# A change to a kernel

A Trainium2 kernel in raw Bass. Each change is traced through the code before it is run; then its result is given, and at the end why.

## The inputs

From the reference program:

~~~python
D_MODEL = 1024
BATCH = 1
SEQ = 256
DEPTH = 1
HEAD_DIM = 64
MOBA_HEADS = 8
SB_HEADS = 8
MOBA_WIDTH = MOBA_HEADS * HEAD_DIM
SB_WIDTH = SB_HEADS * HEAD_DIM
MOBA_BLOCK = 256
MOBA_TOPK = 3
MOBA_Q_CHUNK = 16
SB_Q_BLOCK = 128
MEM_TOKENS = 256
X_HEADS = 4
X_HEAD_DIM = 128
X_WIDTH = X_HEADS * X_HEAD_DIM
D_FF = 4 * D_MODEL
IN_COLS = 3 * MOBA_WIDTH + 3 * SB_WIDTH + 2 * D_MODEL
RMS_EPS = 1e-6
NEG = -1e30
kernel_name = "hybrid_moba_stickbreak_gated_block"
_drawn_inputs = setup_inputs
def setup_inputs(seed: int = 0) -> dict:
    key = jax.random.key(seed)
    ks = jax.random.split(key, 20)
    def w(k, shape, fan_in):
        return jax.random.normal(k, shape, jnp.float32) * (fan_in ** -0.5)
    def gain(k, shape):
        return 1.0 + 0.02 * jax.random.normal(k, shape, jnp.float32)
    L = DEPTH
    return {
        "x": jax.random.normal(ks[0], (BATCH, SEQ, D_MODEL), jnp.float32),
        "mem": jax.random.normal(ks[1], (BATCH, MEM_TOKENS, D_MODEL), jnp.float32),
        "g_mix": gain(ks[2], (L, D_MODEL)),
        "w_in": w(ks[3], (L, D_MODEL, IN_COLS), D_MODEL),
        "w_br_moba": w(ks[4], (L, MOBA_WIDTH, D_MODEL), MOBA_WIDTH),
        "w_br_sb": w(ks[5], (L, SB_WIDTH, D_MODEL), SB_WIDTH),
        "w_out": w(ks[6], (L, D_MODEL, D_MODEL), D_MODEL),
        "g_cross": gain(ks[7], (L, D_MODEL)),
        "g_mem": gain(ks[8], (L, D_MODEL)),
        "w_xq": w(ks[9], (L, D_MODEL, X_WIDTH), D_MODEL),
        "w_xkv": w(ks[10], (L, D_MODEL, 2 * X_WIDTH), D_MODEL),
        "w_xo": w(ks[11], (L, X_WIDTH, D_MODEL), X_WIDTH),
        "g_mlp": gain(ks[12], (L, D_MODEL)),
        "w_up": w(ks[13], (L, D_MODEL, D_FF), D_MODEL),
        "w_down": w(ks[14], (L, D_FF, D_MODEL), D_FF),
        "g_final": gain(ks[15], (D_MODEL,)),
    }
def setup_inputs(seed=0):
    import zlib
    import numpy as np
    out = dict(_drawn_inputs(seed))
    spreads = {}
    factors = {'g_mix': 5.273, 'g_cross': 8.0, 'g_mem': 8.0, 'g_mlp': 9.989, 'g_final': 8.056}
    for name, (base, spread) in spreads.items():
        noise = np.random.default_rng([zlib.crc32(name.encode()), seed]).standard_normal(out[name].shape)
        drawn = base * np.exp(spread * noise) if base else spread * noise
        out[name] = __import__('jax').numpy.asarray(drawn.astype(out[name].dtype))
    for name, factor in factors.items():
        out[name] = (out[name] * factor).astype(out[name].dtype)
    return out
~~~

## The kernel

This version passes the check below. Parts that the changes do not touch are left out, as marked.

~~~python
import concourse.bass as bass
from concourse import mybir
from contextlib import ExitStack
P = 128
def weight_chunks(width, xw, d, ff):
    qkv, at = 3 * width, {}
    cols = [("w_in", 0, 8, base + 256 * j, 256) for base in (0, qkv) for j in range(4)]
    cols += [("w_in", 4 * j, 4, base, 512) for base in (2 * width, qkv + 2 * width) for j in range(2)]
    at["gate"] = len(cols)
    cols += [("w_in", 0, 8, 2 * qkv + 256 * j, 256) for j in range(2 * d // 256)]
    mem_k = [("w_xkv", 0, 8, 256 * j, 256) for j in range(2)]
    mem_v = [("w_xkv", 4 * j, 4, xw, 512) for j in range(2)]
# ... lines 13 to 31 left out
def hybrid_layer(nc, x, xT, mem, memT, gains, g_final, weights, ff, out):
# ... lines 33 to 35 left out
    SEQ, D = x.shape[1], x.shape[2]
    TOK = SEQ // P
    KT = D // P
    HEADS, DH = 8, 64
    WIDTH = HEADS * DH
    XH, XDH = 4, 128
    XW = XH * XDH
    RING, RAW = 4, 6
    CH = 2048
    PAIRS = ff // (2 * P)
    EPS, NEG = 1e-6, -1e30
    assert (SEQ, TOK, KT) == (256, 2, 8)
    chunks, at_chunk = weight_chunks(WIDTH, XW, D, ff)
    GATE0, BR0, OUT0, XQ0, XO0, UP0 = (at_chunk[n] for n in ("gate", "branch", "out", "xq", "xo", "up"))
# ... lines 50 to 62 left out
    ctx = ExitStack()
    with ctx:
        at = [(nc.sbuf_base + 31) // 32 * 32]
        def place(name, shape, dt=fp32, over=None):
            size = 4
            for s in shape[1:]:
                size *= s
            offset = at[0] if over is None else over
            t = nc.alloc_sbuf_tensor_at(name, shape, dt, offset=offset)
            if over is None:
                at[0] += (size + 31) // 32 * 32
            return t, offset
        def sb(name, shape, dt=fp32, over=None):
            return place(name, shape, dt, over)[0]
        def sem(name):
            return ctx.enter_context(nc.semaphore(name))
        raw, o = place("raw", [P, RAW, CH])
        w_lo = sb("w_lo", [P, RAW, CH], f32r, over=o)
        w_hi = sb("w_hi", [P, RING, CH], f32r)
        res = sb("res", [P, TOK, D])
        hT_hi = sb("hT_hi", [P, KT, SEQ], f32r)
        hT_lo = sb("hT_lo", [P, KT, SEQ], f32r)
        mT_hi = sb("mT_hi", [P, KT, SEQ], f32r)
        mT_lo = sb("mT_lo", [P, KT, SEQ], f32r)
        qkT, o = place("qkT", [P, 16, SEQ])
        zeros = sb("zeros", [P, P], over=o)
        xT_raw = sb("xT_raw", [P, KT, SEQ], over=o + 8192)
        mixT_hi = sb("mixT_hi", [P, KT, SEQ], f32r, over=o)
        mixT_lo = sb("mixT_lo", [P, KT, SEQ], f32r, over=o + 8192)
        xqT = sb("xqT", [P, XH, SEQ], over=o)
        v_tok, o = place("v_tok", [P, TOK, 2 * WIDTH])
        mkT = sb("mkT", [P, XH, SEQ], over=o)
        mv_tok = sb("mv_tok", [P, TOK, XW], over=o + 4096)
        gfin = sb("gfin", [P, D], over=o)
        gateT, o = place("gateT", [P, 16, SEQ])
        xs = sb("xs", [P, TOK, D], over=o)
        memT_raw = sb("memT_raw", [P, KT, SEQ], over=o)
        mem_tok = sb("mem_tok", [P, TOK, D], over=o + 8192)
        aT_hi = sb("aT_hi", [P, 8, SEQ], f32r)
        aT_lo = sb("aT_lo", [P, 8, SEQ], f32r)
        alibi, o = place("alibi", [P, HEADS, SEQ])
# ... lines 104 to 113 stand in the diff
        x_pT = sb("x_pT", [P, XH, 512], over=o + 8192)
# ... lines 115 to 121 stand in the diff
        gT = sb("gT", [P, 32])
        rstd_diag = sb("rstd_diag", [P, SEQ])
        rstd_row = sb("rstd_row", [P, 2, SEQ])
        mem_row = sb("mem_row", [P, 2, SEQ])
        half = sb("half", [P, 2])
# ... lines 127 to 136 stand in the diff
        x_bias = sb("x_bias", [P, XH, 2])
        x_sum = sb("x_sum", [P, XH, 2])
        x_rsum = sb("x_rsum", [P, XH, 2])
# ... lines 140 to 150 stand in the diff
        piece_hi, piece_lo = sem("piece_hi"), sem("piece_lo")
        diag_ready, row_done, row_ready = sem("diag_ready"), sem("row_done"), sem("row_ready")
        gains_in, memT_in, mem_in, gfin_in = sem("gains_in"), sem("memT_in"), sem("mem_in"), sem("gfin_in")
        raw_in = [sem(f"raw_in{s}") for s in range(RAW)]
        stored = sem("stored")
        ident_ready, masks_ready, alibi_ready = sem("ident_ready"), sem("masks_ready"), sem("alibi_ready")
        zeros_ready = sem("zeros_ready")
        pool_step, dve_step = sem("pool_step"), sem("dve_step")
        w_hi_ready, w_lo_ready, w_used = sem("w_hi_ready"), sem("w_lo_ready"), sem("w_used")
        half_ready, sumsq_act, sumsq_dve = sem("half_ready"), sem("sumsq_act"), sem("sumsq_dve")
        rstd_ready = sem("rstd_ready")
        NAMES = {X: "x", MEM: "mem", X1: "x1", X2: "x2"}
        transposed = {n: sem(f"{NAMES[n]}_transposed") for n in (X1, X2)}
        hi_done = {n: sem(f"{s}_hi_done") for n, s in NAMES.items()}
# ... lines 165 to 171 stand in the diff
        att_hi, att_lo = sem("att_hi"), sem("att_lo")
        sig_ready = sem("sig_ready")
        mixed, mix_hi, mix_lo = sem("mixed"), sem("mix_hi"), sem("mix_lo")
        x1_ready, x2_ready = sem("x1_ready"), sem("x2_ready")
        mk_evac, mv_evac, xq_evac = sem("mk_evac"), sem("mv_evac"), sem("xq_evac")
        x_s, x_biased, x_exp, x_normed = sem("x_s"), sem("x_biased"), sem("x_exp"), sem("x_normed")
        x_t, x_pt, x_av, xo_hi, xo_lo = sem("x_t"), sem("x_pt"), sem("x_av"), sem("xo_hi"), sem("xo_lo")
        u_relu, u_sq, u_hi, u_lo = sem("u_relu"), sem("u_sq"), sem("u_hi"), sem("u_lo")
        tile_done, x3_ready, gained = sem("tile_done"), sem("x3_ready"), sem("gained")
        fin, fin_act = sem("fin"), sem("fin_act")
        block = ctx.enter_context(nc.Block())
        @block.sync
        def _(sp):
            def load(c, slot, used=None):
                if used is not None:
                    sp.wait_ge(w_used, used)
                sp.dma_start(raw[:, slot, :], weights[bass.ds(c, 1), :, :].rearrange("c p n -> (c p) n"))\
                    .then_inc(raw_in[slot], 16)
            def load_piece(i):
                c, k0, k1 = PIECES[i]
                cols = slice(k0 * 256, k1 * 256)
                sp.dma_start(raw[:, c, cols], weights[c, :, cols]).then_inc(raw_in[c] if k1 == KT else piece_in[i], 16)
            for q, (k0, k1) in enumerate(X_PIECES):
                sp.dma_start(xT_raw[:, k0:k1, :], xT[:, k0:k1, :]).then_inc(xT_in[q], 16)
# ... lines 196 to 199 left out
            for t in range(TOK):
                sp.dma_start(res[:, t, :], x[0, t * P:(t + 1) * P, :]).then_inc(x_in[t], 16)
            for c in range(4, LOOP0):
                load(c, c % RAW, c - RAW + 1 if c >= RAW else None)
                if c == 8:
                    sp.dma_start(mem_tok[:, :, :], mem[0, :, :].rearrange("(t p) d -> p t d", p=P)).then_inc(mem_in, 16)
                if c == 9:
                    sp.wait_ge(sumsq_act, 1)
                    sp.wait_ge(sumsq_dve, 1)
                    sp.dma_start(memT_raw[:, :, :], memT[:, :, :]).then_inc(memT_in, 16)
# ... lines 210 to 213 left out
            sp.wait_ge(x_av, XH)
            sp.dma_start(gfin[:, :], g_final.rearrange("(a d) -> a d", a=1).to_broadcast([P, D])).then_inc(gfin_in, 16)
            for t in range(TOK):
                sp.wait_ge(fin, t + 1)
                if t == TOK - 1:
                    sp.wait_ge(fin_act, 1)
                sp.dma_start(out[0, t * P:(t + 1) * P, :], xs[:, t, :]).then_inc(stored, 16)
            sp.wait_ge(stored, 16 * TOK)
        @block.gpsimd
        def _(pool):
            steps = [0]
            def step(ins):
                steps[0] += 1
                ins.then_inc(pool_step, 1)
                pool.wait_ge(pool_step, steps[0])
            nc.gpsimd.memset(half[:, :], -0.5).then_inc(half_ready, 1)
            step(nc.gpsimd.memset(ident[:, :], 0.0))
            nc.gpsimd.affine_select(out=ident[:, :], in_=ident[:, :], compare_op=ALU.not_equal, fill=1.0, base=0,
                                    pattern=[[-1, P]], channel_multiplier=1).then_inc(ident_ready, 1)
            def rsqrt(n, t0=0, t1=TOK):
                step(nc.gpsimd.tensor_scalar(var[:, n, t0:t1], stat[:, n, t0:t1], 1.0 / D, EPS, ALU.mult, ALU.add))
                nc.gpsimd.tensor_tensor(rstd[:, n, t0:t1], var[:, n, t0:t1], half[:, t0:t1], ALU.pow)\
                    .then_inc(rstd_ready, 1)
            pool.wait_ge(half_ready, 1)
# ... lines 238 to 245 stand in the diff
                                         compare_op=ALU.is_gt, fill=NEG, base=0, pattern=[[0, 2], [1, P]],
                                         channel_multiplier=-1))
            nc.gpsimd.tensor_copy(ident_r[:, :], ident[:, :]).then_inc(masks_ready, 1)
            step(nc.gpsimd.iota(alibi[:, 0, :], pattern=[[1, SEQ]], base=-P, channel_multiplier=-1,
                                allow_small_or_imprecise_dtypes=True))
            for h in range(HEADS - 1, -1, -1):
                step(nc.gpsimd.tensor_scalar(alibi[:, h, :], alibi[:, 0, :], 2.0 ** (-8.0 * (h + 1) / HEADS), 0.0,
                                             ALU.mult, ALU.add))
            for h in range(HEADS):
                last = nc.gpsimd.affine_select(out=alibi[:, h, :], in_=alibi[:, h, :], compare_op=ALU.is_ge, fill=NEG,
                                               base=P, pattern=[[-1, SEQ]], channel_multiplier=1)
                last.then_inc(alibi_ready, 1)
            pool.wait_ge(sumsq_dve, 2)
            rsqrt(MEM)
            pool.wait_ge(sumsq_dve, 3)
            rsqrt(X1)
            for t in range(TOK):
                pool.wait_ge(sumsq_act, 2 * t + 3)
                step(nc.gpsimd.tensor_scalar(var[:, X3, t:t + 1], x3_ms[:, t, 0:1], x3_ms[:, t, 1:2], EPS, ALU.add,
                                             ALU.add))
# ... lines 266 to 277 left out
        def _(act):
            copy = nc.scalar.activation
            nc.scalar.preload_act_table_set("natural_log_exp_and_others")
            act.dma_start(gT[:, :], gains[:, :]).then_inc(gains_in, 16)
            def split_hi(slot, rslot, arrived, used):
                act.wait_ge(raw_in[rslot], arrived)
                if used is not None:
                    act.wait_ge(w_used, used)
                copy(w_hi[:, slot, :], raw[:, rslot, :], ACT.Copy).then_inc(w_hi_ready, 1)
            def split(c):
                split_hi(c % RING, c % RAW, 16 * (c // RAW + 1), c - RING + 1 if c >= RING else None)
            def high_T(n, k, dst, g):
                act.wait_ge(transposed[n], bank_full(n, k))
                copy(dst[:, k, :], t_tile(n, k), ACT.Copy, scale=gT[:, g + k:g + k + 1]).then_inc(hi_done[n], 1)
# ... lines 292 to 294 left out
            def split_piece(i):
                c, k0, k1 = PIECES[i]
                cols = slice(k0 * 256, k1 * 256)
                act.wait_ge(raw_in[c] if k1 == KT else piece_in[i], 16)
                copy(w_hi[:, c, cols], raw[:, c, cols], ACT.Copy)\
                    .then_inc(w_hi_ready if k1 == KT else piece_hi, 1)
            act.wait_ge(gains_in, 16)
            for q, (k0, k1) in enumerate(X_PIECES):
                act.wait_ge(xT_in[q], 16)
                for k in range(k0, k1):
                    high_in(X, k, hT_hi, xT_raw, G_MIX)
                split_piece(q)
            for i in range(len(X_PIECES), len(PIECES)):
                split_piece(i)
            split(3)
            act.wait_ge(x_in[0], 16)
            copy(xs[:, 0, :], res[:, 0, :], ACT.Square, accum_out=stat[:, X, 0:1]).then_inc(sumsq_act, 1)
            for c in range(4, 12):
                split(c)
            act.wait_ge(rstd_ready, 1)
            def v_out(b):
                act.wait_ge(w_used, 10 + 2 * b)
                for t in range(TOK):
# ... lines 318 to 343 stand in the diff
            v_out(0)
            split(13)
            for k in range(KT):
                high_in(MEM, k, mT_hi, memT_raw, G_MEM)
                if k == KT // 2:
# ... lines 349 to 364 stand in the diff
                    s = gateT[:, 8 * b + 4 * n:8 * b + 4 * n + 4, :]
                    copy(s, s, ACT.Sigmoid).then_inc(sig_ready, 1)
                if n == 0:
                    split(24)
            for j in range(4):
                act.wait_ge(mixed, j + 1)
                copy(flat(mixT_hi[:, 2 * j:2 * j + 2, :]), gated_a[:, j % 2, :], ACT.Copy).then_inc(mix_hi, 1)
                if j == 1:
                    split(25)
                    split(26)
# ... lines 375 to 380 left out
            for k in range(KT):
                high_T(X1, k, hT_hi, G_CROSS)
            split(32)
            split(33)
            for j in range(2):
                act.wait_ge(w_used, XQ0 + j + 1)
                copy(flat(xqT[:, 2 * j:2 * j + 2, :]), bank[(7, 4)[j]][:, :], ACT.Copy).then_inc(xq_evac, 1)
                if j == 0:
                    split(34)
            for h in range(XH):
                act.wait_ge(x_biased, h + 1)
                for t in range(TOK):
                    last = copy(x_p[:, h, SEQ * t:SEQ * t + SEQ], bank[X_S[h]][:, SEQ * t:SEQ * t + SEQ], ACT.Exp,
                                bias=x_bias[:, h, t:t + 1], scale=x_scale[:, t:t + 1],
                                accum_out=x_sum[:, h, t:t + 1])
                last.then_inc(x_exp, 1)
            act.wait_ge(w_used, MV[1] + 1)
# ... lines 398 to 402 left out
            for p in range(2):
                act.wait_ge(x_av, 2 * p + 2)
                copy(flat(aT_hi[:, 2 * p:2 * p + 2, :]), bank[p][:, :], ACT.Copy).then_inc(xo_hi, 1)
# ... lines 406 to 411 left out
            def square_relu(b, used, relu_free, mine):
                act.wait_ge(w_used, used)
                if relu_free is not None:
                    act.wait_ge(u_sq, relu_free)
                copy(relu[:, b, :], bank[b][:, :], ACT.Relu).then_inc(u_relu, 1)
# ... lines 417 to 430 left out
            for t in range(TOK):
                for c in range(2):
                    act.wait_ge(x3_ready, 2 * t + c + 1)
                    copy((relu, relu2)[t][:, c, :], res[:, t, 512 * c:512 * c + 512], ACT.Square, scale=D ** -0.5,
                         accum_out=x3_ms[:, t, c:c + 1]).then_inc(sumsq_act, 1)
# ... lines 436 to 439 left out
        def _(dve):
            steps = [0]
            def step(ins):
                steps[0] += 1
                ins.then_inc(dve_step, 1)
                dve.wait_ge(dve_step, steps[0])
            sub = ALU.subtract
            def low(dst, whole, high):
                return nc.vector.tensor_tensor(dst, whole, high.bitcast(fp32), sub)
# ... lines 449 to 451 left out
            def split(c):
                split_lo(c % RING, c % RAW, c + 1)
            def low_T(n, k, hi, lo, g):
                dve.wait_ge(hi_done[n], bank_full(n, k))
                nc.vector.scalar_tensor_tensor(lo[:, k, :], t_tile(n, k), gT[:, g + k:g + k + 1],
                                               hi[:, k, :].bitcast(fp32), ALU.mult, sub).then_inc(lo_done[n], 1)
# ... lines 458 to 460 left out
            def low_in(n, k, hi, lo, whole, g):
                dve.wait_ge(hi_done[n], k + 1)
                nc.vector.scalar_tensor_tensor(lo[:, k, :], whole[:, k, :], gT[:, g + k:g + k + 1],
                                               hi[:, k, :].bitcast(fp32), ALU.mult, sub).then_inc(lo_done[n], 1)
            def split_piece(i):
                c, k0, k1 = PIECES[i]
                cols = slice(k0 * 256, k1 * 256)
                dve.wait_ge(*((w_hi_ready, c + 1) if k1 == KT else (piece_hi, piece_no(i))))
                low(w_lo[:, c, cols], raw[:, c, cols], w_hi[:, c, cols])\
                    .then_inc(w_lo_ready if k1 == KT else piece_lo, 1)
            def diagonal(n, rows):
                dve.wait_ge(rstd_ready, rows)
                for t in range(TOK):
                    last = nc.vector.tensor_scalar(rstd_diag[:, t * P:(t + 1) * P], ident[:, :], rstd[:, n, t:t + 1],
                                                   -1.0, ALU.mult, ALU.mult)
                last.then_inc(diag_ready, 1)
            def spread(dst, b, rows):
                dve.wait_ge(row_done, rows)
                for j in range(2):
                    last = nc.vector.tensor_copy(dst[:, j, :], bank[b][:, 0:SEQ])
                last.then_inc(row_ready, 1)
            nc.vector.memset(zeros[:, :], 0.0).then_inc(zeros_ready, 1)
            dve.wait_ge(gains_in, 16)
            for q, (k0, k1) in enumerate(X_PIECES):
                for k in range(k0, k1):
                    low_in(X, k, hT_hi, hT_lo, xT_raw, G_MIX)
# ... lines 487 to 495 left out
            spread(rstd_row, X_ROW_BANK, 1)
            dve.wait_ge(row_ready, 1)
            for c in range(8):
                dve.wait_ge(w_used, c + 1)
                nc.vector.scalar_tensor_tensor(flat(qkT[:, 2 * c:2 * c + 2, :]), bank[c][:, :],
                                               DH ** -0.5 if c % 4 < 2 else 1.0, flat(rstd_row[:, :, :]),
                                               ALU.mult, ALU.mult).then_inc(qk_evac, 1)
                split(c + 5)
            dve.wait_ge(mem_in, 16)
            for t in range(TOK):
# ... lines 506 to 560 stand in the diff
                dve.wait_ge(w_used, MK[i] + 1)
                nc.vector.tensor_tensor(flat(mkT[:, 2 * i:2 * i + 2, :]), bank[b][:, :], flat(mem_row[:, :, :]),
                                        ALU.mult).then_inc(mk_evac, 1)
            mem_k_out(0, 3)
            for j in range(4):
                n, jj = j // 2, j % 2
                dve.wait_ge(w_used, BR0 + 2 * n + 1)
                dve.wait_ge(sig_ready, 2 * n + 1)
                if j >= 2:
                    dve.wait_ge(mix_hi, j - 1)
                nc.vector.tensor_tensor(gated_a[:, jj, :], bank[4 * n + jj][:, :], flat(gateT[:, 2 * j:2 * j + 2, :]),
                                        ALU.mult)
                dve.wait_ge(w_used, BR0 + 2 * n + 2)
                dve.wait_ge(sig_ready, 2 * n + 2)
                step(nc.vector.tensor_tensor(gated_b[:, jj, :], bank[4 * n + 2 + jj][:, :],
                                             flat(gateT[:, 8 + 2 * j:10 + 2 * j, :]), ALU.mult))
                nc.vector.tensor_tensor(gated_a[:, jj, :], gated_a[:, jj, :], gated_b[:, jj, :], ALU.add)\
# ... lines 578 to 586 left out
            def wait_tile(t, c, n, used):
                i = 2 * t + c
                dve.wait_ge(*((tile_done, 3 * n + i + 1) if i < 3 else (w_used, used)))
            def add_residual(n, used, banks, done):
                for t in range(TOK):
                    for c in range(2):
                        wait_tile(t, c, n, used)
                        s = res[:, t, 512 * c:512 * c + 512]
                        last = nc.vector.tensor_tensor(s, bank[banks[2 * t + c]][:, :], s, ALU.add)
                    last.then_inc(done, 1)
# ... lines 597 to 603 left out
            for t in range(TOK):
                last = sum_squares(xs[:, t, :], res[:, t, :], X1, t)
            last.then_inc(sumsq_dve, 1)
# ... lines 607 to 617 left out
            for h in range(XH):
                dve.wait_ge(x_exp, h + 1)
                step(nc.vector.reciprocal(x_rsum[:, h, :], x_sum[:, h, :]))
                for t in range(TOK):
                    s = x_p[:, h, SEQ * t:SEQ * t + SEQ]
                    last = nc.vector.tensor_scalar(s, s, x_rsum[:, h, t:t + 1], None, ALU.mult)
# ... lines 624 to 648 left out
            for t in range(TOK):
                last = sum_squares(xs[:, t, :], res[:, t, :], X2, t)
# ... lines 651 to 685 left out
        def _(pe):
            mm, tr = nc.tensor.matmul, nc.tensor.transpose
            def weights_T(c, xh, xl, k0, nk, outs, used, kt_wait=None, between=None):
# ... lines 689 to 694 left out
                for k, m in order:
# ... lines 696 to 700 left out
                    wh, wl = w_hi[:, c % RING, at_:at_ + P], w_lo[:, c % RAW, at_:at_ + P]
                    first = k == 0 and (m == 0 or not kt_wait)
                    for n, (w, v) in enumerate(((wh, xh), (wh, xl), (wl, xh))):
                        last = mm(outs[m], w, v[:, k0 + k, :], start=first and n == 0, stop=k == nk - 1 and n == 2,
                                  skip_group_check=bool(kt_wait))
                last.then_inc(w_used, 1)
            def weights_move(chunk, xh, xl, k0, nk, outs, used, start, stop, tiles=False, between=None):
                cols = CH // nk
                wh, wl = w_hi[:, chunk % RING, :], w_lo[:, chunk % RAW, :]
                pe.wait_ge(w_lo_ready, used)
                for t in range(TOK):
                    for cs in ([[0], [1]] if tiles else [range(cols // 512)]):
                        for k in range(nk):
# ... lines 714 to 716 left out
                            for n, (s, w) in enumerate(((sh, wh), (sh, wl), (sl, wh))):
                                for c in cs:
                                    last = mm(outs[t][c], s, w[:, k * cols + 512 * c:k * cols + 512 * c + 512],
                                              start=start and k == 0 and n == 0, stop=stop and k == nk - 1 and n == 2)
                        if tiles and (t, cs) != (TOK - 1, [1]):
                            last.then_inc(tile_done, 1)
                last.then_inc(w_used, 1)
            def halves(b):
                return [bank[b][:, 0:SEQ], bank[b][:, SEQ:2 * SEQ]]
            def transpose_stream(n, src, ready):
                for t in range(TOK):
                    pe.wait_ge(ready, t + 1)
                    for k in range(KT):
                        last = tr(t_tile(n, k)[:, t * P:(t + 1) * P], src[:, t, k * P:(k + 1) * P], ident[:, :])
                        if t == TOK - 1:
                            last.then_inc(transposed[n], 1)
            pe.wait_ge(zeros_ready, 1)
            for _ in range(WARM_UP):
                mm(bank[7][:, 0:P], zeros[:, :], zeros[:, :], start=True, stop=True)
            def pieces_of(c):
                def wait(k):
                    if c == 0:
                        pe.wait_ge(lo_done[X], k + 1)
                    for i, (chunk, k0, k1) in enumerate(PIECES):
                        if (chunk, k0) == (c, k):
                            pe.wait_ge(*((w_lo_ready, c + 1) if k1 == KT else (piece_lo, piece_no(i))))
                return wait
# ... lines 744 to 774 stand in the diff
                    pe.wait_ge(qk_evac, 2)
                weights_move(c, hT_hi, hT_lo, 4 * j, 4, [[bank[V_BANKS[b][t]]] for t in range(TOK)], c + 1,
                             j == 0, j == 1)
# ... lines 778 to 837 stand in the diff
                    o = 4 * n + 2 * b
# ... lines 839 to 845 stand in the diff
                pe.wait_ge(mix_lo, j + 1)
                if j == 0:
                    pe.wait_ge(mixed, 2)
                weights_move(c, mixT_hi, mixT_lo, 2 * j, 2, [[bank[0], bank[1]], [bank[2], bank[3]]], c + 1,
                             j == 0, j == 3, tiles=j == 3)
            pe.wait_ge(mix_lo, 4)
            weights_T(MK[1], mT_hi, mT_lo, 0, KT, halves(4), MK[1] + 1)
            transpose_stream(X1, res, x1_ready)
            mv_out = [[bank[b]] for b in MV_BANKS]
            weights_move(MV[0], mT_hi, mT_lo, 0, 4, mv_out, MV[0] + 1, True, False)
            pe.wait_ge(lo_done[X1], KT)
            pe.wait_ge(mk_evac, 2)
            def cross_scores(p):
                pe.wait_ge(xq_evac, p + 1)
                for h in (2 * p, 2 * p + 1):
                    for t in range(TOK):
                        last = mm(bank[X_S[h]][:, SEQ * t:SEQ * t + SEQ], xqT[:, h, t * P:(t + 1) * P], mkT[:, h, :],
                                  start=True, stop=True)
                    last.then_inc(x_s, 1)
# ... lines 865 to 868 left out
            for h in range(XH):
                pe.wait_ge(x_normed, h + 1)
                b_ = bank[X_PT[h]]
                for kt in range(2):
                    for t in range(TOK):
                        last = tr(b_[:, SEQ * kt + P * t:SEQ * kt + P * t + P],
                                  x_p[:, h, SEQ * t + P * kt:SEQ * t + P * kt + P], ident[:, :])
                last.then_inc(x_t, 1)
            pe.wait_ge(mv_evac, TOK)
            for h in range(XH):
                pe.wait_ge(x_pt, h + 1)
                for kt in range(2):
                    last = mm(bank[h // 2][:, SEQ * (h % 2):SEQ * (h % 2) + SEQ], mv_tok[:, kt, XDH * h:XDH * h + XDH],
                              x_pT[:, h, SEQ * kt:SEQ * kt + SEQ], start=kt == 0, stop=kt == 1)
                last.then_inc(x_av, 1)
# ... lines 884 to 888 left out
            def up(u, i=0, kt_wait=None):
# ... lines 890 to 892 left out
                weights_T(c, hT_hi, hT_lo, 0, KT, halves(u % 2), BODY * i + (c + 1), kt_wait)
# ... lines 894 to 932 left out
~~~

## The check

Each version is built for the chip and then run in the instruction-level simulator with its race detector on. The run must end, and the outputs must be finite and agree with the reference within bounds. A version can fail by a data race, a semaphore race, a deadlock, NaN or inf, wrong values, a read of memory that it has not written, or a refusal by the build. The simulator fills memory that was never written with NaN and refuses most reads of bytes that still belong to an earlier tile.

## Change 1, to the kernel above

~~~diff
--- before.py
+++ after.py
@@ -104,10 +104,10 @@
         mo_u = sb("mo_u", [P, 2, 384])
         mo_pT = sb("mo_pT", [P, 2, 384])
         sb_aT = sb("sb_aT", [P, 2, 384])
-        sb_t = sb("sb_t", [P, 384])
-        sb_sp = sb("sb_sp", [P, 384])
-        sp_hi = sb("sp_hi", [P, 384], f32r)
-        sp_lo = sb("sp_lo", [P, 384], f32r)
+        sb_t, o_t = place("sb_t", [P, 2, 384])
+        sp_hi = sb("sp_hi", [P, 2, 384], f32r, over=o_t)
+        sb_sp, o_sp = place("sb_sp", [P, 2, 384])
+        sp_lo = sb("sp_lo", [P, 2, 384], f32r, over=o_sp)
         gated_a = sb("gated_a", [P, 2, 512], over=o)
         gated_b = sb("gated_b", [P, 2, 512], over=o + 4096)
         x_p = sb("x_p", [P, XH, 512], over=o)
@@ -115,7 +115,8 @@
         relu = sb("relu", [P, 2, 512], over=o)
         relu2 = sb("relu2", [P, 2, 512], over=o + 4096)
         ident = sb("ident", [P, P])
-        neg_ones = sb("neg_ones", [P, P])
+        neg_ones_r = sb("neg_ones_r", [P, P], f32r)
+        neg_ones = neg_ones_r[:, :].bitcast(fp32)
         ident_r = sb("ident_r", [P, P], f32r)
         neg_tri_r = sb("neg_tri_r", [P, P], f32r)
         future_r = sb("future_r", [P, 2, P], f32r)
@@ -127,10 +128,10 @@
         stat = sb("stat", [P, 5, 2])
         var = sb("var", [P, 5, 2])
         rstd = sb("rstd", [P, 5, 2])
-        mo_max = sb("mo_max", [P, 2])
-        mo_nmax = sb("mo_nmax", [P, 2])
-        mo_sum = sb("mo_sum", [P, 2])
-        mo_rsum = sb("mo_rsum", [P, 2])
+        mo_max = sb("mo_max", [P, 4])
+        mo_nmax = sb("mo_nmax", [P, 4])
+        mo_sum = sb("mo_sum", [P, 4])
+        mo_rsum = sb("mo_rsum", [P, 4])
         x3_ms = sb("x3_ms", [P, TOK, 2])
         x_scale = sb("x_scale", [P, 2])
         x_max = sb("x_max", [P, XH, 2])
@@ -140,11 +141,12 @@
         assert at[0] <= nc.sbuf_usable_end
         X, MEM, X1, X2, X3 = range(5)
         G_MIX, G_CROSS, G_MEM, G_MLP = range(0, 32, 8)
-        bank = [ctx.enter_context(nc.psum_tensor(f"bank{i}", [P, 512], fp32))[:, :] for i in range(8)]
-        MO_S, MO_PT, SB_Z, MO_O, SB_O = 2, 3, (4, 5), 6, 7
+        banks = ctx.enter_context(nc.psum_tensor("bank", [P, 8, 512], fp32))
+        bank = [banks[:, i, :] for i in range(8)]
+        MO_S, MO_PT, SB_Z, ATT_O = (2, 3), (6, 3), (4, 5), 7
         WARM_UP = 8
         V_BANKS, MV_BANKS, X_S, X_PT = ((0, 1), (6, 7)), (5, 2), (0, 1, 3, 6), (7, 4, 3, 6)
-        X_ROW_BANK, MEM_ROW_BANK = 7, 3
+        X_ROW_BANK, MEM_ROW_BANK = 7, 1
         x_in = [sem(f"x_in{t}") for t in range(TOK)]
         xT_in = [sem(f"xT_in{q}") for q in range(len(X_PIECES))]
         piece_in = [sem(f"piece_in{i}") for i in range(len(PIECES))]
@@ -165,7 +167,7 @@
         lo_done = {n: sem(f"{s}_lo_done") for n, s in NAMES.items()}
         qk_evac, v_evac, gate_evac = sem("qk_evac"), sem("v_evac"), sem("gate_evac")
         mo_s, mo_biased, mo_exp, mo_normed = sem("mo_s"), sem("mo_biased"), sem("mo_exp"), sem("mo_normed")
-        mo_t, mo_pt, mo_av = sem("mo_t"), sem("mo_pt"), sem("mo_av")
+        mo_t, mo_pt = sem("mo_t"), sem("mo_pt")
         sb_z, sb_abs, sb_e, sb_ln = sem("sb_z"), sem("sb_abs"), sem("sb_e"), sem("sb_ln")
         sb_raw, sp_hi_done, sp_lo_done, sb_c = sem("sb_raw"), sem("sp_hi_done"), sem("sp_lo_done"), sem("sb_c")
         sb_exp, sb_av = sem("sb_exp"), sem("sb_av")
@@ -238,8 +240,8 @@
             pool.wait_ge(sumsq_act, 1)
             pool.wait_ge(sumsq_dve, 1)
             rsqrt(X)
-            step(nc.gpsimd.memset(neg_ones[:, :], -1.0))
-            nc.gpsimd.affine_select(out=neg_tri_r[:, :], in_=neg_ones[:, :], compare_op=ALU.is_ge, fill=0.0, base=0,
+            step(nc.gpsimd.memset(neg_ones, -1.0))
+            nc.gpsimd.affine_select(out=neg_tri_r[:, :], in_=neg_ones, compare_op=ALU.is_ge, fill=0.0, base=0,
                                     pattern=[[-1, P]], channel_multiplier=1).then_inc(masks_ready, 1)
             step(nc.gpsimd.memset(future_r[:, :, :].bitcast(fp32), 0.0))
             step(nc.gpsimd.affine_select(out=future_r[:, :, :], in_=future_r[:, :, :].bitcast(fp32),
@@ -318,26 +320,27 @@
                     copy(v_tok[:, t, b * WIDTH:(b + 1) * WIDTH], bank[V_BANKS[b][t]][:, :], ACT.Copy,
                          scale=rstd[:, X, t:t + 1]).then_inc(v_evac, 1)
             def att_high(p):
-                act.wait_ge(mo_av, 2 * p + 2)
-                copy(aT_hi[:, p, :], bank[MO_O][:, 0:SEQ], ACT.Copy).then_inc(att_hi, 1)
-                act.wait_ge(sb_av, 2 * p + 2)
-                copy(aT_hi[:, 4 + p, :], bank[SB_O][:, 0:SEQ], ACT.Copy).then_inc(att_hi, 1)
-            def softplus_exp(h):
-                act.wait_ge(sb_z, h + 1)
-                if h:
-                    act.wait_ge(sb_raw, h)
-                copy(sb_t[:, :], bank[SB_Z[h % 2]][:, 0:384], ACT.Abs).then_inc(sb_abs, 1)
-                act.wait_ge(sb_abs, h + 1)
-                copy(sb_t[:, :], sb_t[:, :], ACT.Exp, scale=-1.0).then_inc(sb_e, 1)
-                act.wait_ge(sb_e, h + 1)
-                copy(sb_t[:, :], sb_t[:, :], ACT.Ln, bias=1.0).then_inc(sb_ln, 1)
-                act.wait_ge(mo_biased, h + 1)
-                for q, (a, b) in enumerate(((0, 128), (128, 384))):
-                    last = copy(mo_u[:, h % 2, a:b], mo_u[:, h % 2, a:b], ACT.Exp, bias=mo_nmax[:, q:q + 1],
-                                accum_out=mo_sum[:, q:q + 1])
+                act.wait_ge(sb_av, p + 1)
+                copy(aT_hi[:, p:p + 5:4, :], bank[ATT_O].rearrange("p (b q) -> p b q", b=2), ACT.Copy)\
+                    .then_inc(att_hi, 1)
+            def softplus_exp(p):
+                act.wait_ge(sb_z, p + 1)
+                if p:
+                    act.wait_ge(sb_c, p)
+                copy(sb_t[:, :, :], banks[:, SB_Z[0]:SB_Z[1] + 1, 0:384], ACT.Abs).then_inc(sb_abs, 1)
+                act.wait_ge(sb_abs, p + 1)
+                copy(sb_t[:, :, :], sb_t[:, :, :], ACT.Exp, scale=-1.0).then_inc(sb_e, 1)
+                act.wait_ge(sb_e, p + 1)
+                copy(sb_t[:, :, :], sb_t[:, :, :], ACT.Ln, bias=1.0).then_inc(sb_ln, 1)
+                act.wait_ge(mo_biased, p + 1)
+                for i in range(2):
+                    for q, (a, b) in enumerate(((0, 128), (128, 384))):
+                        last = copy(mo_u[:, i, a:b], mo_u[:, i, a:b], ACT.Exp,
+                                    bias=mo_nmax[:, 2 * i + q:2 * i + q + 1],
+                                    accum_out=mo_sum[:, 2 * i + q:2 * i + q + 1])
                 last.then_inc(mo_exp, 1)
-                act.wait_ge(sb_raw, h + 1)
-                copy(sp_hi[:, :], sb_sp[:, :], ACT.Copy).then_inc(sp_hi_done, 1)
+                act.wait_ge(sb_raw, p + 1)
+                copy(sp_hi[:, :, :], sb_sp[:, :, :], ACT.Copy).then_inc(sp_hi_done, 1)
             act.wait_ge(memT_in, 16)
             split(12)
             softplus_exp(0)
@@ -349,16 +352,16 @@
                     split(14)
             v_out(1)
             split(15)
-            for h in range(HEADS):
-                act.wait_ge(sb_c, h + 1)
-                if h >= 2:
-                    act.wait_ge(sb_av, h - 1)
-                copy(sb_aT[:, h % 2, :], bank[SB_Z[h % 2]][:, 0:384], ACT.Exp).then_inc(sb_exp, 1)
-                if h + 1 < HEADS:
-                    softplus_exp(h + 1)
-                split(GATE0 + h + 4)
-                if h % 2:
-                    att_high(h // 2)
+            for p in range(HEADS // 2):
+                act.wait_ge(sb_c, p + 1)
+                if p:
+                    act.wait_ge(sb_av, p)
+                copy(sb_aT[:, :, :], banks[:, SB_Z[0]:SB_Z[1] + 1, 0:384], ACT.Exp).then_inc(sb_exp, 1)
+                split(GATE0 + 2 * p + 4)
+                if p + 1 < HEADS // 2:
+                    softplus_exp(p + 1)
+                att_high(p)
+                split(GATE0 + 2 * p + 5)
             act.wait_ge(gate_evac, 8)
             for n in range(2):
                 for b in range(2):
@@ -506,55 +509,62 @@
                 last = sum_squares(mem_tok[:, t, :], mem_tok[:, t, :], MEM, t)
             last.then_inc(sumsq_dve, 1)
             def att_low(p):
-                for b, o in enumerate((MO_O, SB_O)):
-                    dve.wait_ge(att_hi, 2 * p + b + 1)
-                    low(aT_lo[:, 4 * b + p, :], bank[o][:, 0:SEQ], aT_hi[:, 4 * b + p, :]).then_inc(att_lo, 1)
-            def scores(h):
-                dve.wait_ge(mo_s, h + 1)
-                if h >= 2:
-                    dve.wait_ge(mo_t, h - 1)
-                for q, (a, b, c) in enumerate(((0, 128, 128), (128, 384, 0))):
-                    last = nc.vector.tensor_tensor_reduce(out=mo_u[:, h % 2, a:b], in0=bank[MO_S][:, a:b],
-                                                          in1=alibi[:, h, c:SEQ], scale=1.0, scalar=-3e38,
-                                                          op0=ALU.add, op1=ALU.max, accum_out=mo_max[:, q:q + 1])
+                dve.wait_ge(att_hi, p + 1)
+                low(aT_lo[:, p:p + 5:4, :], bank[ATT_O].rearrange("p (b q) -> p b q", b=2), aT_hi[:, p:p + 5:4, :])\
+                    .then_inc(att_lo, 1)
+            def scores(p):
+                dve.wait_ge(mo_s, p + 1)
+                if p:
+                    dve.wait_ge(mo_t, p)
+                for i in range(2):
+                    for q, (a, b, c) in enumerate(((0, 128, 128), (128, 384, 0))):
+                        last = nc.vector.tensor_tensor_reduce(out=mo_u[:, i, a:b], in0=bank[MO_S[i]][:, a:b],
+                                                              in1=alibi[:, 2 * p + i, c:SEQ], scale=1.0, scalar=-3e38,
+                                                              op0=ALU.add, op1=ALU.max,
+                                                              accum_out=mo_max[:, 2 * i + q:2 * i + q + 1])
                 step(last)
                 nc.vector.tensor_scalar(mo_nmax[:, :], mo_max[:, :], -1.0, None, ALU.mult).then_inc(mo_biased, 1)
-                dve.wait_ge(sb_ln, h + 1)
-                if h:
-                    dve.wait_ge(sb_c, h)
-                nc.vector.scalar_tensor_tensor(sb_sp[:, :], bank[SB_Z[h % 2]][:, 0:384], 0.0, sb_t[:, :],
+                dve.wait_ge(sb_ln, p + 1)
+                nc.vector.scalar_tensor_tensor(sb_sp[:, :, :], banks[:, SB_Z[0]:SB_Z[1] + 1, 0:384], 0.0, sb_t[:, :, :],
                                                ALU.max, ALU.add).then_inc(sb_raw, 1)
-                dve.wait_ge(mo_exp, h + 1)
+                dve.wait_ge(mo_exp, p + 1)
                 step(nc.vector.reciprocal(mo_rsum[:, :], mo_sum[:, :]))
-                for q, (a, b) in enumerate(((0, 128), (128, 384))):
-                    last = nc.vector.tensor_scalar(mo_u[:, h % 2, a:b], mo_u[:, h % 2, a:b], mo_rsum[:, q:q + 1], None,
-                                                   ALU.mult)
+                for i in range(2):
+                    for q, (a, b) in enumerate(((0, 128), (128, 384))):
+                        last = nc.vector.tensor_scalar(mo_u[:, i, a:b], mo_u[:, i, a:b],
+                                                       mo_rsum[:, 2 * i + q:2 * i + q + 1], None, ALU.mult)
                 last.then_inc(mo_normed, 1)
-                dve.wait_ge(sp_hi_done, h + 1)
-                low(sp_lo[:, :], sb_sp[:, :], sp_hi[:, :]).then_inc(sp_lo_done, 1)
+                dve.wait_ge(sp_hi_done, p + 1)
+                low(sp_lo[:, :, :], sb_sp[:, :, :], sp_hi[:, :, :]).then_inc(sp_lo_done, 1)
             dve.wait_ge(alibi_ready, HEADS)
             scores(0)
             diagonal(MEM, 2)
             split(13)
-            spread(mem_row, MEM_ROW_BANK, 2)
             for k in range(KT):
                 low_in(MEM, k, mT_hi, mT_lo, memT_raw, G_MEM)
                 if k == KT // 2:
                     split(14)
             split(15)
-            for h in range(HEADS):
-                dve.wait_ge(mo_t, h + 1)
-                if h >= 2:
-                    dve.wait_ge(mo_av, h - 1)
-                nc.vector.tensor_copy(mo_pT[:, h % 2, :], bank[MO_PT][:, 0:384]).then_inc(mo_pt, 1)
-                if h + 1 < HEADS:
-                    scores(h + 1)
+            spread(mem_row, MEM_ROW_BANK, 2)
+            def gate_out(h):
                 dve.wait_ge(w_used, GATE0 + h + 1)
                 nc.vector.tensor_tensor(flat(gateT[:, 2 * h:2 * h + 2, :]), bank[h % 2][:, :],
                                         flat(rstd_row[:, :, :]), ALU.mult).then_inc(gate_evac, 1)
-                split(GATE0 + h + 4)
-                if h % 2:
-                    att_low(h // 2)
+            dve.wait_ge(lo_done[MEM], KT)
+            for p in range(HEADS // 2):
+                gate_out(2 * p)
+                dve.wait_ge(mo_t, p + 1)
+                if p:
+                    dve.wait_ge(sb_av, p)
+                for i in range(2):
+                    last = nc.vector.tensor_copy(mo_pT[:, i, :], bank[MO_PT[i]][:, 0:384])
+                last.then_inc(mo_pt, 1)
+                split(GATE0 + 2 * p + 4)
+                if p + 1 < HEADS // 2:
+                    scores(p + 1)
+                gate_out(2 * p + 1)
+                att_low(p)
+                split(GATE0 + 2 * p + 5)
             split(24)
             def mem_k_out(i, b):
                 dve.wait_ge(row_ready, 2)
@@ -744,31 +754,38 @@
             def spread_rstd(b, n):
                 pe.wait_ge(masks_ready, 1)
                 pe.wait_ge(diag_ready, n)
-                mm(bank[b][:, 0:SEQ], neg_ones[:, :], rstd_diag[:, :], start=True, stop=True).then_inc(row_done, 1)
+                mm(bank[b][:, 0:SEQ], neg_ones, rstd_diag[:, :], start=True, stop=True).then_inc(row_done, 1)
             for c in range(8):
                 if c == X_ROW_BANK:
                     pe.wait_ge(row_ready, 1)
                 weights_T(c, hT_hi, hT_lo, 0, KT, halves(c), c + 1 if c > 2 else None,
                           pieces_of(c) if c <= 2 else None,
                           (lambda: spread_rstd(X_ROW_BANK, 1)) if c == 3 else None)
-            def scores(h):
-                r = slice(DH * (h % 2), DH * (h % 2) + DH)
-                q, k = qkT[r, h // 2, :], qkT[r, 4 + h // 2, :]
-                s = bank[MO_S]
-                if h:
-                    pe.wait_ge(mo_biased, h)
-                mm(s[:, 0:128], q[:, 0:P], k[:, 0:P], start=True, stop=True)
-                mm(s[:, 128:384], q[:, P:SEQ], k, start=True, stop=True).then_inc(mo_s, 1)
-                q, k = qkT[r, 8 + h // 2, :], qkT[r, 12 + h // 2, :]
-                z = bank[SB_Z[h % 2]]
-                if h >= 2:
-                    pe.wait_ge(sb_exp, h - 1)
-                mm(z[:, 0:256], k[:, 0:P], q, start=True, stop=False, skip_group_check=True)
-                mm(z[:, 256:384], k[:, P:SEQ], q[:, P:SEQ], start=False, stop=False, skip_group_check=True)
-                if h == 0:
+            def scores(p):
+                if p:
+                    pe.wait_ge(mo_pt, p)
+                    pe.wait_ge(sb_exp, p)
+                heads = [(i, slice(DH * i, DH * i + DH)) for i in range(2)]
+                for i, r in heads:
+                    q, k = qkT[r, p, :], qkT[r, 4 + p, :]
+                    mm(bank[MO_S[i]][:, 0:128], q[:, 0:P], k[:, 0:P], start=True, stop=True)
+                for i, r in heads:
+                    q, k = qkT[r, p, :], qkT[r, 4 + p, :]
+                    last = mm(bank[MO_S[i]][:, 128:384], q[:, P:SEQ], k, start=True, stop=True)
+                last.then_inc(mo_s, 1)
+                for i, r in heads:
+                    q, k = qkT[r, 8 + p, :], qkT[r, 12 + p, :]
+                    mm(bank[SB_Z[i]][:, 0:256], k[:, 0:P], q, start=True, stop=False, skip_group_check=True)
+                for i, r in heads:
+                    q, k = qkT[r, 8 + p, :], qkT[r, 12 + p, :]
+                    mm(bank[SB_Z[i]][:, 256:384], k[:, P:SEQ], q[:, P:SEQ], start=False, stop=False,
+                       skip_group_check=True)
+                if p == 0:
                     pe.wait_ge(masks_ready, 2)
-                mm(z[:, 0:384].rearrange("p (b q) -> p b q", b=3)[:, 0:3:2, :], ident_r[:, :], future_r[:, :, :],
-                   start=False, stop=False, skip_group_check=True).then_inc(sb_z, 1)
+                for i in range(2):
+                    last = mm(bank[SB_Z[i]][:, 0:384].rearrange("p (b q) -> p b q", b=3)[:, 0:3:2, :], ident_r[:, :],
+                              future_r[:, :, :], start=False, stop=False, skip_group_check=True)
+                last.then_inc(sb_z, 1)
             for c in range(8, 12):
                 b, j = divmod(c - 8, 2)
                 if c == 8:
@@ -778,60 +795,66 @@
                 if c == 9:
                     pe.wait_ge(qk_evac, 8)
                     scores(0)
-                if c == 10:
+            def gate(h, m):
+                c = GATE0 + h
+                for kk in range(KT):
+                    a = kk * 256 + m * P
+                    wh, wl = w_hi[:, c % RING, a:a + P], w_lo[:, c % RAW, a:a + P]
+                    for n, (w, v) in enumerate(((wh, hT_hi), (wh, hT_lo), (wl, hT_hi))):
+                        last = mm(halves(h % 2)[m], w, v[:, kk, :], start=kk == 0 and n == 0,
+                                  stop=kk == KT - 1 and n == 2)
+                return last
+            def attended(p):
+                o = bank[ATT_O]
+                for b, a_ in enumerate((mo_pT, sb_aT)):
+                    if b == 1:
+                        pe.wait_ge(sb_exp, p + 1)
+                    for kt, (qa, qb, ka, kb) in enumerate(((0, 256, 0, 256), (128, 256, 256, 384))):
+                        for i in range(2):
+                            v0 = b * WIDTH + DH * (2 * p + i)
+                            last = mm(o[DH * i:DH * i + DH, SEQ * b + qa:SEQ * b + qb], v_tok[:, kt, v0:v0 + DH],
+                                      a_[:, i, ka:kb], start=b == 0 and kt == 0, stop=kt == 1, skip_group_check=True)
+                last.then_inc(sb_av, 1)
+            for p in range(HEADS // 2):
+                if p == 0:
+                    pe.wait_ge(v_evac, 2)
                     spread_rstd(MEM_ROW_BANK, 2)
-            for h in range(HEADS):
-                c = GATE0 + h
-                if h == 0:
-                    pe.wait_ge(v_evac, 2)
-                if h >= 2:
-                    pe.wait_ge(gate_evac, h - 1)
-                pe.wait_ge(w_lo_ready, c + 1)
-                for m in range(2):
-                    for kk in range(KT):
-                        a = kk * 256 + m * P
-                        wh, wl = w_hi[:, c % RING, a:a + P], w_lo[:, c % RAW, a:a + P]
-                        for n, (w, v) in enumerate(((wh, hT_hi), (wh, hT_lo), (wl, hT_hi))):
-                            last = mm(halves(h % 2)[m], w, v[:, kk, :], start=kk == 0 and n == 0,
-                                      stop=kk == KT - 1 and n == 2)
-                    if m == 0:
-                        z = bank[SB_Z[h % 2]]
-                        pe.wait_ge(sb_raw, h + 1)
-                        mm(z[:, 128:256], neg_ones[:, :], sb_sp[:, 256:384], start=False, stop=False,
+                else:
+                    pe.wait_ge(gate_evac, 2 * p - 1)
+                pe.wait_ge(w_lo_ready, GATE0 + 2 * p + 1)
+                gate(2 * p, 0)
+                gate(2 * p, 1).then_inc(w_used, 1)
+                pe.wait_ge(sp_lo_done, p + 1)
+                for i in range(2):
+                    z = bank[SB_Z[i]]
+                    for sp in (sp_hi, sp_lo):
+                        mm(z[:, 128:256], neg_ones_r[:, :], sp[:, i, 256:384], start=False, stop=False,
                            skip_group_check=True)
-                        pe.wait_ge(sp_lo_done, h + 1)
-                        mm(z[:, 0:384], neg_tri_r[:, :], sp_hi[:, :], start=False, stop=False, skip_group_check=True)
-                        mm(z[:, 0:384], neg_tri_r[:, :], sp_lo[:, :], start=False, stop=True,
-                           skip_group_check=True).then_inc(sb_c, 1)
-                        pe.wait_ge(mo_normed, h + 1)
-                        if h:
-                            pe.wait_ge(mo_pt, h)
-                        else:
-                            pe.wait_ge(row_ready, 2)
-                        for j in range(3):
-                            t = tr(bank[MO_PT][:, P * j:P * j + P], mo_u[:, h % 2, P * j:P * j + P], ident[:, :])
-                        t.then_inc(mo_t, 1)
-                        if h + 1 < HEADS:
-                            scores(h + 1)
-                last.then_inc(w_used, 1)
-                r = slice(DH * (h % 2), DH * (h % 2) + DH)
-                pe.wait_ge(mo_pt, h + 1)
-                if h == 0:
+                    mm(z[:, 0:384], neg_tri_r[:, :], sp_hi[:, i, :], start=False, stop=False, skip_group_check=True)
+                    last = mm(z[:, 0:384], neg_tri_r[:, :], sp_lo[:, i, :], start=False, stop=True,
+                              skip_group_check=True)
+                last.then_inc(sb_c, 1)
+                pe.wait_ge(mo_normed, p + 1)
+                if p == 0:
                     pe.wait_ge(v_evac, 4)
-                if h >= 2 and h % 2 == 0:
-                    pe.wait_ge(att_lo, h)
-                for b, (o, a_, done) in enumerate(((bank[MO_O], mo_pT, mo_av), (bank[SB_O], sb_aT, sb_av))):
-                    if b == 1:
-                        pe.wait_ge(sb_exp, h + 1)
-                    v0 = b * WIDTH + DH * h
-                    a_ = a_[:, h % 2, :]
-                    mm(o[r, 0:256], v_tok[:, 0, v0:v0 + DH], a_[:, 0:256], start=True, stop=False)
-                    mm(o[r, 128:256], v_tok[:, 1, v0:v0 + DH], a_[:, 256:384], start=False, stop=True)\
-                        .then_inc(done, 1)
+                for i in range(2):
+                    for j in range(3):
+                        t = tr(bank[MO_PT[i]][:, P * j:P * j + P], mo_u[:, i, P * j:P * j + P], ident[:, :])
+                t.then_inc(mo_t, 1)
+                pe.wait_ge(*((gate_evac, 2 * p) if p else (row_ready, 2)))
+                pe.wait_ge(w_lo_ready, GATE0 + 2 * p + 2)
+                gate(2 * p + 1, 0)
+                if p + 1 < HEADS // 2:
+                    scores(p + 1)
+                gate(2 * p + 1, 1).then_inc(w_used, 1)
+                pe.wait_ge(mo_pt, p + 1)
+                if p:
+                    pe.wait_ge(att_lo, p)
+                attended(p)
             pe.wait_ge(lo_done[MEM], KT)
             weights_T(MK[0], mT_hi, mT_lo, 0, KT, halves(3), MK[0] + 1)
             pe.wait_ge(gate_evac, 8)
-            pe.wait_ge(att_lo, 8)
+            pe.wait_ge(att_lo, 4)
             for n in range(2):
                 for b in range(2):
                     c = BR0 + 2 * n + b
@@ -839,7 +862,7 @@
                     if c == BR0 + 1:
                         pe.wait_ge(mk_evac, 1)
                     if c == BR0 + 2:
-                        pe.wait_ge(sb_exp, HEADS)
+                        pe.wait_ge(sb_exp, HEADS // 2)
                     weights_T(c, aT_hi, aT_lo, 4 * b, 4, halves(o) + halves(o + 1), c + 1)
             for j in range(4):
                 c = OUT0 + j
~~~

### Trace

1. Hunks in order.
 - SBUF: `sb_t`, `sb_sp` become [P,2,384]. `sp_hi` lies over `sb_t` and `sp_lo` over `sb_sp`.
 - `neg_ones` becomes an fp32 view of f32r `neg_ones_r`. The `mo_max` family becomes [P,4].
 - PSUM: one [P,8,512] tensor. MO_S=(2,3), MO_PT=(6,3), SB_Z=(4,5), ATT_O=7, MEM_ROW_BANK=1.
 - `mo_av` goes. Pool memset and select use the view.
 - ACT: `att_high`, `softplus_exp` and the loop go by pair p.
 - DVE: `att_low`, `scores`, `gate_out`, the loop by pair; `spread(mem_row...)` moves after `split(15)`.
 - PE: `scores(p)`, `gate`, `attended` and the loop by pair; the MEM row spread moves to p=0. Later waits become `att_lo` 4 and `sb_exp` 4.

2. Space. Before: 4 x 1536 = 6144 bytes for the four softplus buffers; after: 2 x 3072 = 6144. [P,4] is 16 bytes, padded to 32 as [P,2] was. `x_pT` at o+8192 still covers mo_u, mo_pT and sb_aT (9216 bytes). PSUM is 8 x 2 KiB = 16 KiB, the whole partition. No growth.

3. Does `sp_hi` overwrite `sb_t` too early? ACT writes it after `act.wait_ge(sb_raw, p + 1)`, which DVE's read of `sb_t` increments. `sp_lo` replaces `sb_sp` in one DVE subtract, element on element, after `sp_hi_done`, so ACT has finished reading. For the next pair, ACT's Abs writes those bytes after `act.wait_ge(sb_c, p)`, the last PE read of both. DVE's next `sb_sp` write waits `sb_ln` p+1, which follows that ACT wait. Closed, although DVE's own `sb_c` wait was removed.

4. Banks 4,5. `sb_z` precedes Abs. DVE reads only after `sb_ln`, so ACT and DVE do not meet in the bank. PE adds the cumulative terms after `sp_lo_done`, later than DVE's read; the removed `sb_raw` wait is implied. ACT's Exp follows `sb_c`; PE's next start there follows `pe.wait_ge(sb_exp, p)`. A single ACT read spans two banks; the Trainium skill's advanced-details page allows one instruction to read several PSUM banks. DVE has one PSUM input. The accumulation: cols 0:256 start, 256:384 written onto cleared bits, the rest adds. In-bank order is preserved per head.

5. Banks 2,3,6. At p=0 banks 2,3 were freed by `qk_evac` 8. Transposes go into 6 and 3 after `mo_normed` 1, so DVE has read S in bank 3, and after `v_evac` 4, so V in bank 6 has gone. `scores(1)` writes 2,3 after `mo_pt` 1, the copy of both transpose banks. At p=1 the bank 6 transposes follow that same wait. `mo_u` is rewritten by DVE after `mo_t` p; `mo_pT` after `sb_av` p. `mo_nmax` is rewritten only after DVE has passed `mo_exp` of the previous pair. Closed.

6. Bank 7 in `attended`. Question: does one head's start erase the other's sum? i=0 writes partitions 0-63 (quadrants 0,1), i=1 64-127 (quadrants 2,3). The Trainium skill's PSUM page says a start clears the bank only on the quadrants written. Both starts come in b=0, kt=0. kt=1 adds to cols 128:256. For b=1, kt=0 the bits of cols 256:512 are clear, so it overwrites; kt=1 adds to 384:512. These are column tiles, which may share a bank. Re-use: `pe.wait_ge(att_lo, p)` follows both the ACT and the DVE read. The aT slice `p:p+5:4` at p=3 is 3,7, within 8. Matches.

7. Heads and row tiles. `scores` alternates K=64 tiles at partitions 0 and 64, but each i has its own bank, so two row tiles never share one. `alibi[:, 2 * p + i]`, `qkT[r, p]`, `4 + p`, `8 + p`, `12 + p` and `v0 = b*512 + 64*(2p+i)` agree with the old h.

8. Bank 1 and gates. `spread_rstd(1, 2)` follows `v_evac` 2, which empties banks 0,1. gate(0) uses bank 0; gate(1) waits `row_ready` 2, after DVE has read bank 1. Later gate(2p) waits `gate_evac` 2p-1 and gate(2p+1) waits 2p: bank 0 and bank 1 respectively are free. `gateT` lies over `memT_raw`; DVE waits `lo_done[MEM]` 8, and each `low_in` follows ACT's `hi_done`. Closed.

9. Deadlock, p=0. GATE0 = 12. PE: `w_lo_ready` 13, gate(0), `w_used` 13. `sp_lo_done` 1 comes from DVE `scores(0)`, with ACT's `softplus_exp(0)` before V and no need of the gate. ACT then does v_out(0), 13, MEM, 14, v_out(1), 15. DVE does 13, MEM, 14, 15, spread (PE reaches it after v_out(0)), then `gate_out(0)`. PE increments `sb_c` 1 and `mo_t` 1; DVE increments `mo_pt` 1; ACT increments `sb_exp` 1 and splits chunk 16 on `w_used` 13. DVE split(16) follows. PE's gate(1,0) needs `w_lo_ready` 14, present, then `scores(1)` has both its waits. ACT `softplus_exp(1)` and DVE `scores(1)` exchange signals. PE finishes gate(1), `attended(0)` gives `sb_av` 1; ACT gives `att_hi` 1 and splits 17; DVE follows.

10. Middle and last trips. p=1: `gate_evac` 1, `w_lo_ready` 15 are there; gate(3) needs `gate_evac` 2 from the end of DVE's trip 0. `mo_pt` 2 needs DVE past split(17), whose ACT half needs `w_used` 14. p=3: `w_lo_ready` 19 and 20 from splits 18, 19; ACT and DVE split 22 and 23 on `w_used` 19 and 20. No score call. Final counts: sb_av, att_lo, sb_exp 4, gate_evac 8, equal to the later waits. No cycle.

11. After the loop. MK[0] takes bank 3, whose copy `mo_pt` 4 PE has awaited. Branch banks: 0,1 by `gate_evac` 8; 2,3 by `mk_evac` 1; 4,5 by `sb_exp` 4; 6,7 by `mo_pt` and `att_lo` 4. mkT over v_tok is written after MK[0], later than `attended(3)` in PE order.

12. `neg_ones_r` as f32r operand. The bytes are memset through the fp32 view, and `masks_ready` orders PE; every PE trip has passed `masks_ready` 1. -1.0 needs no rounding, and multiplying by sp_hi and sp_lo gives the full sum to within the split. Could a build rule demand an f32r writer? `future_r` also gets an fp32 memset, but then an f32r write, so it gives no proof. The Trainium skill does not say; this remains the one open risk of refusal.

13. Weighing: every bank, overlay and count closes on a printed wait. The riskiest new access is `sp_hi`/`sp_lo` over the live `sb_t`/`sb_sp`, closed by `act.wait_ge(sb_raw, p + 1)` and `sp_hi_done`, and for the next pair by `act.wait_ge(sb_c, p)`. The residual doubt is a build rule on `neg_ones_r`. The forecast is a pass.

Verdict before the run: it passes the check (chance of passing: 76 in 100).

### Result

The version passed the check. It also gave the right result on a Trainium2 chip.

## Why change 1 passed

A near version failed with a data race:

~~~text
RaceCondition: Single-core race (core 0)
WRITE(gateT_67) without proper synchronization with prior op READ(memT_raw_69) which is DVE instruction #68, but this WRITE is only synchronized with DVE instructions through #66.
[cut]
~~~

From that version to this one:

~~~diff
--- before.py
+++ after.py
@@ -551,4 +551,5 @@
                 nc.vector.tensor_tensor(flat(gateT[:, 2 * h:2 * h + 2, :]), bank[h % 2][:, :],
                                         flat(rstd_row[:, :, :]), ALU.mult).then_inc(gate_evac, 1)
+            dve.wait_ge(lo_done[MEM], KT)
             for p in range(HEADS // 2):
                 gate_out(2 * p)
~~~

The easiest place to break is the first gate write. `gateT` is placed at `o`, and `memT_raw` is laid over the same offset. `gate_out(0)` writes `gateT[:, 0:2, :]`, the bytes of `memT_raw` k = 0 and 1, which `low_in(MEM, ...)` on the same DVE reads shortly before.

The message supplies the rule: the write must be synchronised with that read, and same-engine program order did not count. It names the `memT_raw` read as DVE instruction #68 and says the write was synchronised only through #66. That the write belongs to the early `gate_out` is likely, since the message names the buffers but not the line.

The near version differs in one line, `dve.wait_ge(lo_done[MEM], KT)`. Each of the KT = 8 `low_in` calls increments `lo_done[MEM]`, so the wait covers every read of `memT_raw` before the first gate write.

In the kernel before the change, `scores(h + 1)` came before the gate write. Its `step(last)` waits for a later DVE instruction, which likely covered those reads. The change moves `gate_out(2 * p)` ahead of `scores(p + 1)`, so the explicit wait is needed. The near version on a chip: not run.

The trace in hindsight. Step 8 decided it: "`gateT` lies over `memT_raw`; DVE waits `lo_done[MEM]` 8" is the overlay and the line the near version lacks. Step 13 ranked another overlay, `sp_hi`/`sp_lo`, as riskiest; the near run points to this one.

Step 2 is false in "`x_pT` at o+8192 still covers mo_u, mo_pT and sb_aT (9216 bytes)". `x_pT` is 4 x 512 x 4 = 8192 bytes, so it stops 1024 bytes short of the end of `sb_aT`.

The result settles step 12's doubt: the build accepts `neg_ones_r` filled through its fp32 view. Steps 8 to 10 also lean on `high_in` and `split_lo`, whose bodies are not printed.

To carry over. When a write to an overlaid buffer is moved earlier on its engine, check that a semaphore wait or an explicit drain still covers the last reads of the other name, even reads by that same engine, as this message requires.
